# A change to a kernel

A Trainium2 kernel in raw Bass. Each change is traced through the code before it is run; then its result is given, and at the end why.

## The inputs

From the reference program:

~~~python
D_MODEL = 1024
BATCH = 1
SEQ = 1024
DEPTH = 1
DEC_BATCH = 8
DEC_SEQ = 4
PAST_LEN = 8192
PAGE_SIZE = 128
D_RG = D_MODEL
RG_BLOCKS = 8
RG_BLOCK_W = D_RG // RG_BLOCKS
RG_C = 8.0
CONV_W = 4
D_SSD = D_MODEL
SSD_HEAD_DIM = 64
SSD_HEADS = D_SSD // SSD_HEAD_DIM
SSD_GROUPS = 2
SSD_STATE = 128
SSD_CHUNK = 128
D_SSD_CONV = D_SSD + 2 * SSD_GROUPS * SSD_STATE
D_XA = D_MODEL
MEM_HEADS = 4
MEM_HEAD_DIM = D_XA // MEM_HEADS
N_MEM = 256
D_MIX = D_RG + D_SSD + D_XA
IN_SIZES = (D_RG, D_RG, D_SSD_CONV, D_SSD, SSD_HEADS, D_XA, D_XA)
D_IN = sum(IN_SIZES)
DEEPNORM_ALPHA = (2 * DEPTH) ** 0.25
DEEPNORM_BETA = (8 * DEPTH) ** -0.25
LN_EPS = 1e-5
RMS_EPS = 1e-5
kernel_name = 'hymba_style_rglru_ssd_memxattn_step'
~~~

The reference program's inputs, by name, type and shape:

~~~text
x_prompt: float32 [1, 1024, 1024]
x_sample: float32 [8, 4, 1024]
mem_prompt: float32 [1, 256, 1024]
state_rg_conv: float32 [1, 8, 3, 1024]
state_rg_h: float32 [1, 8, 1024]
state_ssd_conv: float32 [1, 8, 3, 1536]
state_ssd_h: float32 [1, 8, 16, 64, 128]
cache_mem_k: float32 [1, 8, 256, 4, 256]
cache_mem_v: float32 [1, 8, 256, 4, 256]
w_in: float32 [1, 1024, 6672]
rg_conv_w: float32 [1, 4, 1024]
rg_conv_b: float32 [1, 1024]
w_rg_a: float32 [1, 8, 128, 128]
b_rg_a: float32 [1, 1024]
w_rg_i: float32 [1, 8, 128, 128]
b_rg_i: float32 [1, 1024]
rg_lambda: float32 [1, 1024]
ssd_conv_w: float32 [1, 4, 1536]
ssd_conv_b: float32 [1, 1536]
ssd_dt_bias: float32 [1, 16]
ssd_a_log: float32 [1, 16]
ssd_d: float32 [1, 16]
ssd_norm_g: float32 [1, 1024]
w_mem_k: float32 [1, 1024, 1024]
w_mem_v: float32 [1, 1024, 1024]
w_out: float32 [1, 3072, 1024]
ln_g: float32 [1, 1024]
ln_b: float32 [1, 1024]
~~~

## The kernel

This version passes the check below. Parts that the changes do not touch are left out, as marked.

~~~python
from contextlib import ExitStack
import concourse.bass as bass
from concourse import mybir
import numpy as np
F32 = mybir.dt.float32
F32R = mybir.dt.float32r
ALU = mybir.AluOpType
ACT = mybir.ActivationFunctionType
AX = mybir.AxisListType
P = 128
D = 1024
NT = D // P
SEQ, NB, DS = 1024, 8, 4
ST = NB * DS
T = SEQ + ST
# ... lines 16 to 20 left out
XBC = 12
NG, HG, HD, NS = 2, 8, 64, 128
NH = NG * HG
Q = 128
NC = SEQ // Q
MH, MD, NM = 4, 256, 256
NTT = (T + P - 1) // P
ALPHA = 2.0 ** 0.25
EPS = 1e-5
UNIT = 1024
RAW, SLOTS = 3, 5
D_BCAST, D_TURN = 10, 13
STEPS = 2 * NC + NG
AHEAD = SLOTS - 1
PARTS = 4
U_RG = 0
# ... lines 37 to 46 stand in the diff
J_RG = 0
J_DT = J_RG + 2 * NT
J_XBC = J_DT + 1
J_Z = J_XBC + XBC
J_Q = J_Z + NT
J_XG = J_Q + NT
IN_SHAPES = dict(
    xT=(P, NT, T), x_tok=(T, D), memT=(P, NT, NM), w_stream=(UNITS, P, UNIT), w_dt=(P, NT, NH),
    rg_par=(P, NT, 8), rg_state=(P, NT, NB * K1), rg_h0=(P, NT, NB), w_rg=(NT, P, 2, P),
    ssd_par=(P, XBC, 5), ssd_state=(P, XBC, NB * K1), head_par=(NH, 2), chan_par=(P, NT, 2),
    h0T=(NB, P, D), cache_k=(NB, P, NT, NM), cache_v=(NB, P, 2, D), ln=(2, D),
    c_ident=(P, P), c_mask=(P, P), c_smask=(ST, ST), c_sel=(48, NH), c_keep=(NH, Q + ST), c_batch=(ST, NB),
)
OUT_SHAPES = dict(
# ... lines 61 to 65 left out
        self.eng, self.sem, self.n = eng, sem, 0
# ... lines 67 to 75 left out
def hybrid_step(nc, A, O):
    with ExitStack() as top:
        sem_names = {}
        def sem(name):
            s = top.enter_context(nc.semaphore(name))
            sem_names[name] = s
            return s
        def sb(stack, name, shape, dt=F32):
            return stack.enter_context(nc.sbuf_tensor(name, shape, dt))
        xh = sb(top, "xh", [P, NT, T], F32R)
        xl = sb(top, "xl", [P, NT, T], F32R)
        mix = sb(top, "mix", [P, NT, T])
        wraw = sb(top, "wraw", [P, RAW, UNIT])
        whi = sb(top, "whi", [P, SLOTS, UNIT], F32R)
        wlo = sb(top, "wlo", [P, SLOTS, UNIT], F32R)
        ident = sb(top, "ident", [P, P])
# ... lines 92 to 102 stand in the diff
        s_maskr = sb(cg, "s_maskr", [P, P], F32R)
        s_smaskr = sb(cg, "s_smaskr", [ST, ST], F32R)
        c_par = sb(cg, "c_par", [P, XBC, 5])
        c_state = sb(cg, "c_state", [P, XBC, NB * K1])
        d_hp = sb(cg, "d_hp", [NH, 4])
        with ExitStack() as c:
# ... lines 109 to 120 left out
            r_u = sb(c, "r_u", [P, PADW + 1])
            r_th = sb(c, "r_th", [P, PADW + 1])
            r_v = sb(c, "r_v", [P, PADW + 1])
# ... lines 124 to 159 stand in the diff
                c_edge = sb(c, "c_edge", [P, XBC, 27])
                c_xpad = sb(c, "c_xpad", [P, PADW + 1])
                c_y = sb(c, "c_y", [P, 2, PADW + 1])
                c_t = sb(c, "c_t", [P, PADW + 1])
            k_h = sb(cs, "k_h", [P, D])
            k_L = sb(cs, "k_L", [P, 2, HG, Q])
            k_EA = sb(cs, "k_EA", [P, 4, Q])
            k_xs = sb(cs, "k_xs", [P, 2, HG, HD])
            k_xd = sb(cs, "k_xd", [P, 2, HG, HD])
            k_bt = sb(cs, "k_bt", [P, 2, Q])
            e_EA = sb(cs, "e_EA", [P, NG, 4, ST])
            e_bt = sb(cs, "e_bt", [ST, NG, NS])
            e_bm = sb(cs, "e_bm", [ST, 2, NS])
            e_y = sb(cs, "e_y", [P, 4, DS])
        e_h = wraw[:, 0:2, :]
# ... lines 175 to 185 stand in the diff
                a_mx = sb(c, "a_mx", [P, 2, MH])
                a_sm = sb(c, "a_sm", [P, 2, MH])
                b_q = sb(c, "b_q", [P, NT, NB * (ST + DS)])
                b_kv = sb(c, "b_kv", [P, 2, 2 * D])
                b_p = sb(c, "b_p", [ST, MH, NM])
                b_pt = sb(c, "b_pt", [P, NT, ST])
# ... lines 192 to 197 stand in the diff
        lo_done = sem("lo_done")
        proj_ready = sem("proj_ready")
        proj_evac = sem("proj_evac")
        gate_tanh = sem("gate_tanh")
        gate_used = sem("gate_used")
# ... lines 203 to 209 left out
        stored = sem("stored")
# ... lines 211 to 214 left out
        mix_hi, mix_lo = sem("mix_hi"), sem("mix_lo")
        out_ready, out_added = sem("out_ready"), sem("out_added")
        part_in = [sem(f"part_in{i}") for i in range(PARTS)]
        part_out = [sem(f"part_out{i}") for i in range(PARTS)]
        ln_in, ln_var, ln_std = sem("ln_in"), sem("ln_var"), sem("ln_std")
        d_in, d_hi, d_lo, d_last, d_decay = sem("d_in"), sem("d_hi"), sem("d_lo"), sem("d_last"), sem("d_decay")
        d_acum_ready, d_exp, d_diag, d_bcast, d_turned = (sem("d_acum_ready"), sem("d_exp"), sem("d_diag"), sem("d_bcast"),
# ... lines 222 to 229 stand in the diff
        k_zero, k_xt, k_m, k_yd, k_hd = sem("k_zero"), sem("k_xt"), sem("k_m"), sem("k_yd"), sem("k_hd")
        k_dec, k_hm = sem("k_dec"), sem("k_hm")
        e_b, e_hm = sem("e_b"), sem("e_hm")
        e_st, e_hd = sem("e_st"), sem("e_hd")
        hs_in = [sem(f"hs_in{i}") for i in range(2)]
        hs_out = [sem(f"hs_out{i}") for i in range(2)]
# ... lines 236 to 243 stand in the diff
        b_in = [sem("b_in0"), sem("b_in1")]
        b_q_ready, b_used, b_m, b_e, b_n, b_t, b_te = (sem("b_q_ready"), sem("b_used"), sem("b_m"), sem("b_e"),
                                                       sem("b_n"), sem("b_t"), sem("b_te"))
        out_banks = ((3, 4, 5, 6), ((0, 1), (2, 3), (4, 5)), (0, 1, 2, 3))
        def unit_used(n):
            for first, s in ((U_ORG, 0), (U_OSSD, 1), (U_OXA, 2)):
                if first <= n < first + 8:
                    half, j = (n - first) // 4, (n - first) % 4
# ... lines 252 to 271 stand in the diff
            eng.drain().then_inc(phase_done, 1)
            enter_after(eng, name)
        def part_source(n):
            s, half, tt = n // (2 * NTT), n % (2 * NTT) // NTT, n % NTT
            rows = slice(tt * P, min(T, tt * P + P))
            cols = slice(0, D) if s == 2 and half else slice(512 * half, 512 * half + 512)
            return (A["x_tok"] if s == 0 else scratch)[rows, cols]
# ... lines 279 to 281 left out
        def step_shape(e):
            return (ST, NC) if e < 2 else (Q, (e - 2) // 2)
        block = top.enter_context(nc.Block())
        @block.sync
        def _(sp):
            def load_units(a, b):
                for n in range(a, b):
                    if n >= RAW:
                        sp.wait_ge(*split_ready(n - RAW))
                    sp.dma_start(wraw[:, n % RAW, :], A["w_stream"][n]).then_inc(unit_landed[n % RAW], 16)
            sp.dma_start(mix[:, 0, :], A["xT"][:, 0, :]).then_inc(x_in[0], 16)
            load_units(0, 1)
            for k in range(1, NT):
                sp.dma_start(mix[:, k, :], A["xT"][:, k, :]).then_inc(x_in[k], 16)
            sp.dma_start(r_par[:], A["rg_par"]).then_inc(rpar_in, 16)
            sp.dma_start(r_state[:], A["rg_state"]).then_inc(rpar_in, 16)
            sp.dma_start(r_h0[:], A["rg_h0"]).then_inc(rpar_in, 16)
            sp.dma_start(ident[:], A["c_ident"]).then_inc(ident_in, 16)
            for dst, src in ((d_w[:], A["w_dt"].rearrange("p k h -> p (k h)")), (d_hp[:, 0:2], A["head_par"]),
                             (s_cp[:], A["chan_par"]), (s_bat[:], A["c_batch"]), (c_par[:], A["ssd_par"]),
                             (c_state[:], A["ssd_state"])):
                sp.dma_start(dst, src).then_inc(dw_in, 16)
            load_units(1, RAW)
            for i in range(NT):
                if i >= 2:
                    sp.wait_ge(rg_gates, 6 * (i - 1))
                sp.dma_start(r_w[:, i % 2, :], A["w_rg"][i].rearrange("p a c -> p (a c)")).then_inc(rw_in[i % 2], 16)
# ... lines 309 to 311 left out
            for dst, src in ((d_keep[:], A["c_keep"]), (d_c1[:], A["c_mask"]), (d_c2[:], A["c_smask"]),
                             (d_c3[:], A["c_sel"])):
                sp.dma_start(dst, src).then_inc(d_in, 16)
            load_units(U_ORG + AHEAD, U_Z + AHEAD)
            for n in range(U_Z + AHEAD - RAW, U_Z + AHEAD):
                sp.wait_ge(*split_ready(n))
            def load_state(b):
                sp.dma_start(e_h[:, b % 2, :], A["h0T"][b]).then_inc(hs_in[b % 2], 16)
            def store_state(b):
                sp.wait_ge(e_hd, NG * (b + 1))
                sp.dma_start(O["h_sample"][b], e_h[:, b % 2, :]).then_inc(hs_out[b % 2], 16)
            load_state(0)
            load_state(1)
            for b in range(2, NB):
                store_state(b - 2)
                sp.wait_ge(hs_out[b % 2], 16 * (b // 2))
                load_state(b)
            store_state(NB - 2)
# ... lines 330 to 345 stand in the diff
                src = A["cache_k"][n] if n < NB else A["cache_v"][n - NB]
                sp.dma_start(b_kv[:, n % 2, :], src.rearrange("p a c -> p (a c)")).then_inc(b_in[n % 2], 16)
            load_cache(0)
            load_cache(1)
            load_units(U_Q + AHEAD, U_XG + AHEAD)
            for n in range(2, NB + 2):
                load_cache(n)
            for k in range(NT - 2):
                load_units(U_XG + AHEAD + k, U_XG + AHEAD + k + 1)
                load_cache(NB + 2 + k)
            load_units(U_XG + AHEAD + NT - 2, UNITS)
            sp.wait_ge(stored, 96)
        @block.gpsimd
        def _(pool):
            def lo_units(a, b):
                for n in range(a, b):
                    pool.wait_ge(hi_done, n + 1)
                    nc.gpsimd.tensor_tensor(wlo[:, n % SLOTS, :], wraw[:, n % RAW, :],
                                            whi[:, n % SLOTS, :].bitcast(F32), ALU.subtract).then_inc(lo_done, 1)
# ... lines 365 to 384 left out
            pool.wait_ge(*split_ready(U_Z + AHEAD - 1))
            for e in range(STEPS):
# ... lines 387 to 395 left out
                decayed_x(e)
                if e > 2:
# ... lines 398 to 417 stand in the diff
        @block.tensor
        def _(pe):
            mm = nc.tensor.matmul
            def split_product(out, lh, ll, rh, rl, first, last):
                mm(out, lh, rh, start=first, stop=False)
                mm(out, lh, rl, start=False, stop=False)
                return mm(out, ll, rh, start=False, stop=last)
            def project(j, wh, wl, m, bank_free):
                for c in range(3):
                    bank_free(c)
# ... lines 428 to 434 left out
                    last.then_inc(proj_ready, 1)
            def project_unit(j, n, bank_free):
                pe.wait_ge(*split_ready(n))
                project(j, whi[:, n % SLOTS, :], wlo[:, n % SLOTS, :], P, bank_free)
            def project_all(j, n, tiles, freed, before):
                for k in range(tiles):
                    def bank_free(c):
                        if k >= 2:
                            pe.wait_ge(freed, before + 3 * (k - 2) + c + 1)
                    project_unit(j + k, n + k, bank_free)
            def out_project(s, base, after_step=lambda n: None):
                banks = out_banks[s]
                def products(n, j, last_pair):
                    half, tt = n // NTT % 2, n % NTT
                    m = min(P, T - tt * P)
                    if tt == 0:
                        pe.wait_ge(*split_ready(base + 4 * half + j))
                    for k in (2 * j, 2 * j + 1):
                        u = (base + 4 * half + j) % SLOTS
# ... lines 454 to 460 stand in the diff
                for n in range(2 * NTT * s, 2 * NTT * (s + 1)):
                    tt = n % NTT
                    def begin(n):
                        pe.wait_ge(mix_lo, n + 1)
# ... lines 465 to 481 left out
            for i in range(NT):
# ... lines 483 to 485 left out
                def g_bank_free(c):
                    if i:
                        pe.wait_ge(gate_used, 3 * (i - 1) + c + 1)
# ... lines 489 to 589 left out
            for e in range(STEPS):
                before_scan(e)
                if e:
# ... lines 593 to 599 stand in the diff
                    pe.wait_ge(z_const, 1)
                    for g in range(NG):
                        pe.wait_ge(z_ssd, 3 * g + 3)
                        for tt in range(NTT):
                            m = min(P, T - tt * P)
                            last = mm(bank[0:m, 6, g * NTT + tt:g * NTT + tt + 1], z_ss[:, g, tt * P:tt * P + m],
                                      z_one[:, 0:1], start=True, stop=True)
# ... lines 607 to 634 stand in the diff
                pe.wait_ge(a_n, t + 1)
                if t:
# ... lines 637 to 683 left out
            for k in range(NT):
                def bank_free(c):
                    if k >= 2:
                        pe.wait_ge(gate_used, 6 * NT + 3 * (k - 2) + c + 1)
# ... lines 688 to 702 left out
        def _(act):
# ... lines 704 to 706 left out
            def hi_units(upto):
                for n in range(his[0], min(upto, UNITS)):
                    act.wait_ge(unit_landed[n % RAW], 16 * (n // RAW + 1))
                    if n >= SLOTS:
                        act.wait_ge(*unit_used(n - SLOTS))
                    fn(whi[:, n % SLOTS, :], wraw[:, n % RAW, :], ACT.Copy).then_inc(hi_done, 1)
                his[0] = max(his[0], min(upto, UNITS))
            def evac(j, c, dst):
                act.wait_ge(proj_ready, 3 * j + c + 1)
                fn(dst[:, CW * c:CW * c + CW], bank[:, 3 * (j % 2) + c, 0:CW], ACT.Copy).then_inc(proj_evac, 1)
            def evac_padded(j, c, dst):
                act.wait_ge(proj_ready, 3 * j + c + 1)
                src = bank[:, 3 * (j % 2) + c, 0:CW]
                if c < 2:
                    fn(dst[:, K1 + CW * c:K1 + CW * c + CW], src, ACT.Copy).then_inc(proj_evac, 1)
                else:
                    fn(dst[:, K1 + CW * c:K1 + SEQ], src[:, 0:LP], ACT.Copy)
                    fn(padded_samples(dst)[:, :, K1:], src[:, LP:CW].rearrange("p (b i) -> p b i", i=DS),
                       ACT.Copy).then_inc(proj_evac, 1)
            def gate_thirds(j, dst):
                for c in range(3):
                    act.wait_ge(proj_ready, 3 * j + c + 1)
# ... lines 729 to 731 left out
                fn(e, e, ACT.Exp).then_inc(sp_act, 1)
            def softplus_log(turn, w, lw):
# ... lines 734 to 740 stand in the diff
                    back = (2 * NTT,) if s < 2 or n % (2 * NTT) < NTT else (2 * NTT, NTT)
                    for b in back if s else ():
                        act.wait_ge(part_out[(n - b) % PARTS], 16 * ((n - b) // PARTS + 1))
                    src = part_source(n)
                    act.dma_start(part[0:src.shape[0], n % PARTS, 0:src.shape[1]], src).then_inc(part_in[n % PARTS], 16)
                def store(n):
                    act.wait_ge(out_added, n + 1)
                    if part_source(n).shape[1] == D:
# ... lines 749 to 751 left out
                    dst = O["y"][tt * P:tt * P + src.shape[0]] if src.shape[1] == D else (
                        scratch[tt * P:tt * P + src.shape[0], 512 * (n // NTT % 2):512 * (n // NTT % 2) + 512])
                    act.dma_start(dst, part[0:src.shape[0], n % PARTS, 0:src.shape[1]]).then_inc(part_out[n % PARTS], 16)
                n0 = 2 * NTT * s
                load(n0)
                if s == 2:
                    act.dma_start(o_ln[:].rearrange("p a b -> p (a b)"),
                                  A["ln"].rearrange("a b -> (a b)").partition_broadcast(P)).then_inc(ln_in, 16)
                for n in range(n0, n0 + 2 * NTT + 1):
                    q = n - n0
                    if q < 2 * NTT:
# ... lines 763 to 769 stand in the diff
                        act.wait_ge(ln_var, q - NTT)
                        fn(o_mv[0:m, 2:3], o_mv[0:m, 1:2], ACT.Sqrt, bias=o_mv[0:m, 3:4]).then_inc(ln_std, 1)
# ... lines 772 to 777 left out
                hi_units(base + 12)
                for i in range(PARTS):
                    act.wait_ge(part_out[i], 16 * len([n for n in range(n0 + 2 * NTT) if n % PARTS == i]))
            for k in range(NT):
                act.wait_ge(x_in[k], 16)
                fn(xh[:, k, :], mix[:, k, :], ACT.Copy).then_inc(x_hi, 1)
# ... lines 784 to 787 left out
            fn(d_wh[:], d_w[:], ACT.Copy).then_inc(d_hi, 1)
# ... lines 789 to 791 left out
            fn(identr[:], ident[:], ACT.Copy).then_inc(ident_r, 1)
# ... lines 793 to 818 left out
            act.dma_start(O["rg_edge"], r_edge[:]).then_inc(stored, 16)
            act.dma_start(O["rg_last"], r_last[:]).then_inc(stored, 16)
            act.wait_ge(stored, 32)
            end_phase(act, "R")
            def ssd_prelude(q):
                if q == 0:
# ... lines 825 to 830 left out
                    act.wait_ge(mix_lo, 2)
                    for c in range(3):
                        act.wait_ge(proj_ready, 3 * J_DT + c + 1)
# ... lines 834 to 839 left out
                if q == 7:
                    act.wait_ge(d_acum_ready, NC + 1)
                    fn(s_acs[0:NH, :], d_acum[:], ACT.Copy).then_inc(d_hi, 1)
                    act.wait_ge(d_last, 1)
                    fn(d_el[:], d_al[:], ACT.Exp).then_inc(d_exp, 1)
                if q == 8:
                    act.wait_ge(d_rows, 1)
                    fn(d_ts[32:48, :], d_da[:], ACT.Exp).then_inc(d_decay, 1)
            out_steps(0, U_ORG, ssd_prelude)
            end_phase(act, "O0")
            for k in range(XBC):
                if k:
                    act.wait_ge(c_conv, k)
# ... lines 853 to 855 left out
                act.wait_ge(c_conv, k + 1)
                if k:
                    act.wait_ge(c_out, k)
                fn(c_t[:, K1:PADW], c_y[:, k % 2, K1:PADW], ACT.Tanh).then_inc(c_tanh, 1)
            act.dma_start(O["ssd_edge"], c_edge[:]).then_inc(stored, 16)
            act.wait_ge(stored, 48)
            end_phase(act, "C")
            for e in range(STEPS):
# ... lines 864 to 872 left out
                if e >= 3:
                    act.wait_ge(k_yd, e)
# ... lines 875 to 891 stand in the diff
                    act.wait_ge(z_sum, 1)
                    act.wait_ge(z_const, 2)
                    sums = bank[:, 6, 0:NG * NTT].rearrange("p (g t) -> p g t", g=NG)
# ... lines 895 to 916 stand in the diff
                hi_units(U_Q + k + 5)
            def exps(src, mx, sm, dst, ready):
# ... lines 919 to 924 left out
            for t in range(NC):
# ... lines 926 to 932 left out
                fn(a_pt[:].rearrange("p (a b) i -> p a (b i)", a=2), bank[:, 2:4, :], ACT.Copy).then_inc(a_te, 1)
            act.wait_ge(b_m, 1)
            exps(lambda h: bank[0:ST, 6 + h // 2, (h % 2) * NM:(h % 2 + 1) * NM], b_mx, b_sm, b_p, b_e)
            for k in range(NT):
# ... lines 937 to 939 left out
                hi_units(U_XG + k + 5)
                if k == 0:
# ... lines 942 to 947 stand in the diff
        def _(dve):
            own = Steps(dve, dve_step)
            tt_, ts_, stt = nc.vector.tensor_tensor, nc.vector.tensor_scalar, nc.vector.scalar_tensor_tensor
# ... lines 951 to 956 left out
            def softplus_end(turn, z, e, w, lw, out):
                dve.wait_ge(sp_act, 2 * turn + 2)
                for step in (lambda: stt(w, w, -1.0, e, ALU.add, ALU.subtract),
# ... lines 960 to 976 left out
            def gate_thirds(j, n, buf, kept=None):
                for c in range(3):
                    dve.wait_ge(gate_tanh, 3 * n + c + 1)
                    cols = slice(CW * c, CW * c + CW)
                    if c == 2 and kept is not None:
                        own.did(stt(kept, buf[:, SEQ:T], 1.0, bank[:, 3 * (j % 2) + c, LP:CW], ALU.add, ALU.mult))
                        cols = slice(CW * c, SEQ)
                    stt(buf[:, cols], buf[:, cols], 1.0, bank[:, 3 * (j % 2) + c, 0:cols.stop - cols.start], ALU.add,
                        ALU.mult).then_inc(gate_used, 1)
# ... lines 986 to 992 stand in the diff
                for n in range(n0, n0 + 2 * NTT + 1):
# ... lines 994 to 1001 stand in the diff
                    r = n - 1
                    if r == n0:
                        before_first()
                    m = min(P, T - r % NTT * P)
                    full = s == 2 and r - n0 >= NTT
                    dve.wait_ge(out_ready, r + 1)
                    dve.wait_ge(part_in[r % PARTS], 16 * (r // PARTS + 1))
                    row = part[0:m, r % PARTS, :]
                    half = row[:, 512:D] if full else row[:, 0:512]
                    bk = banks[r % len(banks)]
                    if s == 0:
                        last = stt(half, half, ALPHA, bank[0:m, bk, :], ALU.mult, ALU.add)
# ... lines 1014 to 1017 left out
                    else:
                        last = tt_(half, half, bank[0:m, bk, :], ALU.add)
# ... lines 1020 to 1024 left out
                    own.did(nc.vector.bn_stats(o_st[0:m, 0, :], row[:, 0:512]))
                    own.did(nc.vector.bn_stats(o_st[0:m, 1, :], row[:, 512:D]))
                    own.settle()
                    nc.vector.bn_aggr(o_mv[0:m, 0:2], o_st[0:m].rearrange("p a b -> p (a b)")).then_inc(ln_var, 1)
                    dve.wait_ge(ln_std, r - n0 - NTT + 1)
                    own.did(nc.vector.reciprocal(o_mv[0:m, 2:3], o_mv[0:m, 2:3]))
# ... lines 1031 to 1040 stand in the diff
            dve.wait_ge(d_hi, 1)
            tt_(d_wl[:], d_w[:], d_wh[:].bitcast(F32), ALU.subtract).then_inc(d_lo, 1)
            dve.wait_ge(rpar_in, 48)
# ... lines 1044 to 1081 left out
            def ssd_prelude(q):
# ... lines 1083 to 1098 left out
                elif q == 6:
# ... lines 1100 to 1108 left out
                    copy(d_al[:, NC:16], sample(d_acum)[:, :, DS - 1]).then_inc(d_last, 1)
                elif q == 7:
# ... lines 1111 to 1121 left out
                    tt_(d_dg, ident[0:NH, 0:NH].unsqueeze(1).to_broadcast([NH, 16, NH]),
                        d_el[:].unsqueeze(2).to_broadcast([NH, 16, NH]), ALU.mult).then_inc(d_diag, 1)
# ... lines 1124 to 1135 left out
            def finish_xbc(k):
                dve.wait_ge(c_tanh, k + 1)
# ... lines 1138 to 1140 left out
                stt(sample(dst), padded_samples(c_t)[:, :, K1:], 1.0, padded_samples(y)[:, :, K1:], ALU.add,
                    ALU.mult).then_inc(c_out, 1)
            for k in range(XBC):
                if k:
                    dve.wait_ge(c_conv, k)
# ... lines 1146 to 1155 left out
            def decays(e):
# ... lines 1157 to 1177 left out
                tt_(L, L, bank[0:q, 1, P:P + q].unsqueeze(1).to_broadcast([q, HG, q]), ALU.mult).then_inc(k_m, 1)
                if e >= 2:
# ... lines 1180 to 1182 left out
                    tt_(h, h, bank[:, 6, :], ALU.add).then_inc(e_hd, 1)
            def finish_step(e):
# ... lines 1185 to 1201 left out
                if e >= 2:
# ... lines 1203 to 1205 left out
                    tt_(h, h, bank[:, 6, :], ALU.add).then_inc(k_hd, 1)
# ... lines 1207 to 1211 left out
            end_phase(dve, "K")
            nc.vector.memset(z_one[:, 0:1], 1.0).then_inc(z_const, 1)
            nc.vector.memset(z_one[:, 1:2], EPS).then_inc(z_const, 1)
            def channel_gain(k):
                dve.wait_ge(z_sqd, k + 1)
                ts_(mix[:, k, :], mix[:, k, :], s_cp[:, k, 1:2], None, ALU.mult).then_inc(z_g, 1)
# ... lines 1218 to 1223 stand in the diff
            end_phase(dve, "Z")
            def inverse_rms():
                dve.wait_ge(z_std, 2)
                own.did(nc.vector.reciprocal(z_r[:, :, 0:NC], z_r[:, :, 0:NC]))
                own.did(nc.vector.reciprocal(z_r[0:ST, :, NC:NTT], z_r[0:ST, :, NC:NTT]))
# ... lines 1229 to 1240 stand in the diff
            copy(b_q[:].rearrange("p t (b j) -> p t b j", j=ST + DS)[:, :, :, 0:DS],
                 mix[:, :, SEQ:T].rearrange("p t (b i) -> p t b i", i=DS)).then_inc(b_q_ready, 1)
            def attn_out(t):
                dve.wait_ge(a_o, t + 1)
                copy(mix[:, :, t * P:(t + 1) * P].rearrange("p (a b) i -> p a b i", a=2),
                     bank[:, 4:6, :].rearrange("p a (b i) -> p a b i", i=P)).then_inc(a_od, 1)
            def maxima(out, scores, ready):
                own.did(nc.vector.tensor_reduce(out.rearrange("p (a b) -> p a b", a=2),
                                                scores.rearrange("p a (b m) -> p a b m", m=NM), AX.X, ALU.max))
                own.settle()
                ts_(out, out, -(MD ** -0.5), None, ALU.mult).then_inc(ready, 1)
            for t in range(NC):
# ... lines 1253 to 1259 left out
                tt_(a_p, a_p, a_sm[:, t % 2, :].unsqueeze(2).to_broadcast([P, MH, NM]), ALU.mult).then_inc(a_n, 1)
# ... lines 1261 to 1266 left out
            tt_(b_p[:], b_p[:], b_sm[:].unsqueeze(2).to_broadcast([ST, MH, NM]), ALU.mult).then_inc(b_n, 1)
            for k in range(NT):
                gate_thirds(J_XG + k, 2 * NT + k, a_row, b_g[:, k, :])
                stt(mix[:, k, 0:SEQ], mix[:, k, 0:SEQ], 0.5, a_row[:, 0:SEQ], ALU.mult, ALU.mult).then_inc(gate_mixed, 1)
# ... lines 1271 to 1277 left out
OFFSETS = dict(rg_x=0, rg_gate=D, xbc=2 * D, z=2 * D + XBC * P, dt=3 * D + XBC * P, q=3 * D + XBC * P + NH)
# ... lines 1279 to 1282 left out
def lay_out(i):
    w_in, w_out, w_k, w_v = i["w_in"][0], i["w_out"][0], i["w_mem_k"][0], i["w_mem_v"][0]
    def channel_unit(w, c):
        return w[:, c:c + P].reshape(NT, P, P).transpose(1, 0, 2).reshape(P, UNIT)
    def token_unit(w, half, j):
        return w[2 * P * j:2 * P * (j + 1), 512 * half:512 * half + 512].reshape(2, P, 512).transpose(1, 0, 2).reshape(P, UNIT)
    stream = []
    for t in range(NT):
# ... lines 1291 to 1300 stand in the diff
    x_tok = np.concatenate([i["x_prompt"][0], i["x_sample"].reshape(ST, D)])
    f = np.float32
    upper = np.arange(P)[None, :] >= np.arange(P)[:, None]
    same = np.arange(ST)[:, None] // DS == np.arange(ST)[None, :] // DS
    keep = np.ones((NH, Q + ST), f)
    keep[:, 0] = 0
    keep[:, Q::DS] = 0
# ... lines 1308 to 1330 left out
def kernel(**inputs):
# ... lines 1332 to 1335 left out
    A = {k: nc.dram_tensor(f"in_{k}", s, F32, kind="ExternalInput").ap() for k, s in IN_SHAPES.items()}
    O = {k: nc.dram_tensor(f"out_{k}", s, F32, kind="ExternalOutput").ap() for k, s in OUT_SHAPES.items()}
# ... lines 1338 to 1351 left out
~~~

## The check

Each version is built for the chip and then run in the instruction-level simulator with its race detector on. The run must end, and the outputs must be finite and agree with the reference within bounds. A version can fail by a data race, a semaphore race, a deadlock, NaN or inf, wrong values, a read of memory that it has not written, or a refusal by the build. The simulator fills memory that was never written with NaN and refuses most reads of bytes that still belong to an earlier tile. The race detector takes semaphore waits and drains, with what follows from them, as order. Queue order serves between TensorE's matmuls and transposes, except in the row-tile case below; on another engine it does not order a compute instruction's write after an earlier compute instruction's read, whatever the distance. It also counts as data races, when nothing orders them, two engines on one PSUM bank and 32-partition quadrant, reads included; two matmuls from different row tiles of one tiling mode into one bank and quadrant; and two Pool instructions in which different Q7 cores both read or both write the same 16 partitions, the cores being counted from each operand's start partition. A wait on an engine's compute instruction covers its earlier compute instructions. Most reads of SBUF or PSUM bytes last written under another tensor's name are refused, padding included.

## Change 1, to the kernel above

~~~diff
--- before.py
+++ after.py
@@ -37,10 +37,8 @@
 U_ORG = U_RG + 2 * NT
 U_XBC = U_ORG + 8
 U_Z = U_XBC + XBC
-U_OSSD = U_Z + NT
-U_WK = U_OSSD + 8
-U_WV = U_WK + NT
-U_Q = U_WV + 8
+U_OSSD = U_Z + 3 * NT
+U_Q = U_OSSD + 8
 U_XG = U_Q + NT
 U_OXA = U_XG + NT
 UNITS = U_OXA + 8
@@ -92,11 +90,11 @@
         identr = sb(top, "identr", [P, P], F32R)
         bank = top.enter_context(nc.psum_tensor("bank", [P, 8, 512], F32))
         scratch = nc.dram_tensor("partial", [T, D], F32, kind="Internal").ap()
+        s_cp = sb(top, "s_cp", [P, NT, 2])
         cg = top.enter_context(ExitStack())
         s_acs = sb(cg, "s_acs", [48, T], F32R)
         s_tok = sb(cg, "s_tok", [P, NTT, 48])
         s_dec = sb(cg, "s_dec", [P, 16, NH])
-        s_cp = sb(cg, "s_cp", [P, NT, 2])
         s_sel = sb(cg, "s_sel", [48, NH, HD], F32R)
         s_nsel = sb(cg, "s_nsel", [48, NH], F32R)
         s_bat = sb(cg, "s_bat", [ST, NB])
@@ -124,36 +122,22 @@
             r_a = sb(c, "r_a", [P, PADW + 1])
             r_t = sb(c, "r_t", [P, PADW + 1])
             r_g = sb(c, "r_g", [P, T])
-        with ExitStack() as co:
-            o_mh = sb(co, "o_mh", [P, 2, NT, P], F32R)
-            o_ml = sb(co, "o_ml", [P, 2, NT, P], F32R)
-            with ExitStack() as ca:
-                o_half = sb(ca, "o_half", [P, PARTS, D // 2])
-                with ExitStack() as c:
-                    d_ts = sb(c, "d_ts", [48, T])
-                    d_da = sb(c, "d_da", [NH, T])
-                    d_acum = sb(c, "d_acum", [NH, T])
-                    d_keep = sb(c, "d_keep", [NH, Q + ST])
-                    d_al = sb(c, "d_al", [NH, 16])
-                    d_el = sb(c, "d_el", [NH, 16])
-                    d_lw = sb(c, "d_lw", [NH, T])
-                    d_dg = d_lw[:, 0:16 * NH].rearrange("p (a b) -> p a b", b=NH)
-                    d_ones = d_lw[:, 16 * NH:16 * NH + P]
-                    d_c1 = sb(c, "d_c1", [P, P])
-                    d_c2 = sb(c, "d_c2", [ST, ST])
-                    d_c3 = sb(c, "d_c3", [48, NH])
-                z_ss = sb(ca, "z_ss", [P, NG, T])
-                z_r = sb(ca, "z_r", [P, NG, NTT])
-                z_one = sb(ca, "z_one", [P, 2])
-                with ExitStack() as c:
-                    z_t = sb(c, "z_t", [P, T])
-                    z_sq = sb(c, "z_sq", [P, T])
-                m_raw = sb(ca, "m_raw", [P, NT, NM])
-            with ExitStack() as c:
-                o_full = sb(c, "o_full", [P, PARTS, D])
-                o_ln = sb(c, "o_ln", [P, 2, D])
-                o_st = sb(c, "o_st", [P, 2, 6])
-                o_mv = sb(c, "o_mv", [P, 4])
+        with ExitStack() as c:
+            o_mh0 = sb(c, "o_mh0", [P, 2, NT, P], F32R)
+            o_ml0 = sb(c, "o_ml0", [P, 2, NT, P], F32R)
+            o_part0 = sb(c, "o_part0", [P, PARTS, D // 2])
+            d_ts = sb(c, "d_ts", [48, T])
+            d_da = sb(c, "d_da", [NH, T])
+            d_acum = sb(c, "d_acum", [NH, T])
+            d_keep = sb(c, "d_keep", [NH, Q + ST])
+            d_al = sb(c, "d_al", [NH, 16])
+            d_el = sb(c, "d_el", [NH, 16])
+            d_lw = sb(c, "d_lw", [NH, T])
+            d_dg = d_lw[:, 0:16 * NH].rearrange("p (a b) -> p a b", b=NH)
+            d_ones = d_lw[:, 16 * NH:16 * NH + P]
+            d_c1 = sb(c, "d_c1", [P, P])
+            d_c2 = sb(c, "d_c2", [ST, ST])
+            d_c3 = sb(c, "d_c3", [48, NH])
         with ExitStack() as cs:
             bc = sb(cs, "bc", [P, 4, T])
             with ExitStack() as c:
@@ -175,11 +159,15 @@
         e_xd = wraw[0:ST, 2, :].rearrange("p (g h d) -> p g h d", g=NG, h=HG)
         cg.close()
         with ExitStack() as cx:
-            kT = sb(cx, "kT", [P, NT, NM])
-            vm = sb(cx, "vm", [P, 2, D])
+            with ExitStack() as c:
+                kT = sb(c, "kT", [P, NT, NM])
+                vm = sb(c, "vm", [P, 2, D])
+            o_part2 = sb(cx, "o_part2", [P, PARTS, D])
+            m_raw = vm[:].rearrange("p a (k m) -> p (a k) m", m=NM)
             with ExitStack() as c:
                 m_h = sb(c, "m_h", [P, NT, NM], F32R)
                 m_l = sb(c, "m_l", [P, NT, NM], F32R)
+                z_t = sb(c, "z_t", [P, T])
             with ExitStack() as c:
                 a_row = sb(c, "a_row", [P, T])
                 a_pt = sb(c, "a_pt", [P, NT, Q])
@@ -192,6 +180,19 @@
                 b_mx = sb(c, "b_mx", [ST, MH])
                 b_sm = sb(c, "b_sm", [ST, MH])
                 b_g = sb(c, "b_g", [P, NT, ST])
+            o_mh1 = sb(cx, "o_mh1", [P, 2, NT, P], F32R)
+            o_ml1 = sb(cx, "o_ml1", [P, 2, NT, P], F32R)
+            with ExitStack() as c:
+                o_part1 = sb(c, "o_part1", [P, PARTS, D // 2])
+                z_ss = sb(c, "z_ss", [P, NG, T])
+                z_r = sb(c, "z_r", [P, NG, NTT])
+                z_one = sb(c, "z_one", [P, 2])
+                z_sq = sb(c, "z_sq", [P, T])
+            with ExitStack() as c:
+                o_ln = sb(c, "o_ln", [P, 2, D])
+                o_st = sb(c, "o_st", [P, 2, 6])
+                o_mv = sb(c, "o_mv", [P, 4])
+        o_mh, o_ml, o_part = (o_mh0, o_mh1, o_mh1), (o_ml0, o_ml1, o_ml1), (o_part0, o_part1, o_part2)
         a_p = a_row[:, 0:MH * NM].rearrange("p (h m) -> p h m", h=MH)
         unit_landed = [sem(f"unit_landed{i}") for i in range(RAW)]
         hi_done = sem("hi_done")
@@ -222,8 +223,7 @@
                                                     sem("d_turned"))
         d_rows, dw_in, d_free = sem("d_rows"), sem("dw_in"), sem("d_free")
         out_unit = sem("out_unit")
-        lo_dve = sem("lo_dve")
-        c_in, c_conv, c_tanh, c_out = sem("c_in"), sem("c_conv"), sem("c_tanh"), sem("c_out")
+        c_conv, c_tanh, c_out = sem("c_conv"), sem("c_tanh"), sem("c_out")
         k_turned, k_bcast, k_seg = sem("k_turned"), sem("k_bcast"), sem("k_seg")
         k_y, k_st = sem("k_y"), sem("k_st")
         k_exp, k_ea = sem("k_exp"), sem("k_ea")
@@ -236,8 +236,8 @@
         z_const, z_sqd, z_ssd, z_sum, z_std, z_rinv, z_g = (sem("z_const"), sem("z_sqd"), sem("z_ssd"), sem("z_sum"),
                                                             sem("z_std"), sem("z_rinv"), sem("z_g"))
         ln_norm, ln_done = sem("ln_norm"), sem("ln_done")
-        m_in, m_hid, m_lod, kt_ready, kt_evac, v_ready = (sem("m_in"), sem("m_hid"), sem("m_lod"), sem("kt_ready"),
-                                                          sem("kt_evac"), sem("v_ready"))
+        m_in, m_hid, m_lod, kt_ready, kt_evac = sem("m_in"), sem("m_hid"), sem("m_lod"), sem("kt_ready"), sem("kt_evac")
+        v_unit, v_evac = sem("v_unit"), sem("v_evac")
         a_s, a_m, a_e, a_n, a_t, a_te, a_o, a_od = (
             sem("scores_ready"), sem("max_ready"), sem("exp_ready"), sem("probs_ready"), sem("probs_turned"),
             sem("turned_evac"), sem("attn_ready"), sem("attn_evac"))
@@ -252,20 +252,18 @@
                     return (out_ready, NTT * (2 * s + half + 1)) if j == 3 else (out_unit, 3 * (2 * s + half) + j + 1)
             if n < U_ORG:
                 return proj_ready, 3 * (J_RG + n - U_RG + 1)
+            if n < U_Z:
+                return proj_ready, 3 * (J_XBC + n - U_XBC + 1)
             if n < U_OSSD:
-                return proj_ready, 3 * (J_XBC + n - U_XBC + 1)
-            if n < U_WV:
-                return kt_ready, n - U_WK + 1
-            if n < U_Q:
-                return v_ready, (n - U_WV) // 4 + 1
+                k, i = (n - U_Z) // 3, (n - U_Z) % 3
+                if i == 0:
+                    return proj_ready, 3 * (J_Z + k + 1)
+                return (kt_ready, 2 * k + i) if k < 4 else (v_unit, 2 * (k - 4) + i)
             return proj_ready, 3 * (J_Q + n - U_Q + 1)
         phases = {name: i + 1 for i, name in enumerate(
-            ("R", "O0", "C", "K", "Z", "O1", "M", "X", "O2"))}
-        lo_by_dve = range(U_WK + AHEAD, U_Q)
+            ("R", "O0", "C", "K", "Z", "O1", "X", "O2"))}
         def split_ready(n):
-            if n in lo_by_dve:
-                return lo_dve, n - lo_by_dve[0] + 1
-            return lo_done, n + 1 - (len(lo_by_dve) if n >= U_Q else 0)
+            return lo_done, n + 1
         def enter_after(eng, name):
             eng.wait_ge(phase_done, 3 * phases[name])
         def end_phase(eng, name):
@@ -330,16 +328,17 @@
             store_state(NB - 1)
             sp.wait_ge(k_hd, 2 * NC)
             sp.dma_start(O["h_prompt"], k_h[:]).then_inc(stored, 16)
+            enter_after(sp, "K")
+            sp.dma_start(m_raw, A["memT"]).then_inc(m_in, 16)
             for i in range(2):
                 sp.wait_ge(hs_out[i], 16 * NB // 2)
             load_units(U_Z + AHEAD, U_OSSD + AHEAD)
-            enter_after(sp, "Z")
-            sp.wait_ge(z_ssd, 6)
-            sp.dma_start(m_raw[:], A["memT"]).then_inc(m_in, 16)
+            sp.wait_ge(kt_evac, NT)
+            sp.dma_start(O["mem_kT"], kT[:]).then_inc(stored, 16)
+            sp.wait_ge(v_evac, 2)
+            sp.dma_start(O["mem_v"], vm[:]).then_inc(stored, 16)
             load_units(U_OSSD + AHEAD, U_Q + AHEAD)
-            enter_after(sp, "M")
-            sp.dma_start(O["mem_kT"], kT[:]).then_inc(stored, 16)
-            sp.dma_start(O["mem_v"], vm[:]).then_inc(stored, 16)
+            enter_after(sp, "O1")
             def load_cache(n):
                 if n >= 2:
                     sp.wait_ge(b_used, n - 1)
@@ -398,20 +397,19 @@
                     decay_prompt_state(e - 1)
             decay_prompt_state(STEPS - 1)
             for k in range(NT):
-                lo_units(U_Z + AHEAD + k, U_Z + AHEAD + k + 1)
+                lo_units(U_Z + AHEAD + 3 * k, U_Z + AHEAD + 3 * k + 3)
                 if k % 4:
                     pool.wait_ge(z_sqd, k + 1)
                     if k % 4 > 1:
                         pool.wait_ge(z_ssd, k - 1 - k // 4)
                     nc.gpsimd.tensor_tensor(z_ss[:, k // 4, :], z_ss[:, k // 4, :], z_sq[:], ALU.add).then_inc(z_ssd, 1)
-            lo_units(U_Z + AHEAD + NT, lo_by_dve[0])
-            lo_units(U_Q, UNITS)
+            lo_units(U_OSSD + AHEAD, UNITS)
             pool.wait_ge(ln_in, 16)
             for r in range(NTT):
                 m = min(P, T - r * P)
                 n = 5 * NTT + r
                 pool.wait_ge(ln_norm, r + 1)
-                row = o_full[0:m, n % PARTS, :]
+                row = o_part[2][0:m, n % PARTS, :]
                 nc.gpsimd.tensor_tensor(row, row, o_ln[0:m, 0, :], ALU.mult).then_inc(ln_done, 1)
                 pool.wait_ge(ln_done, 2 * r + 1)
                 nc.gpsimd.tensor_tensor(row, row, o_ln[0:m, 1, :], ALU.add).then_inc(ln_done, 1)
@@ -454,7 +452,7 @@
                         wc = slice((k % 2) * 512, (k % 2) * 512 + 512)
                         bk = banks[n % len(banks)]
                         o = bank[0:m, bk[k // 4] if s == 1 else bk, :]
-                        last = split_product(o, o_mh[:, n % 2, k, 0:m], o_ml[:, n % 2, k, 0:m], whi[:, u, wc],
+                        last = split_product(o, o_mh[s][:, n % 2, k, 0:m], o_ml[s][:, n % 2, k, 0:m], whi[:, u, wc],
                                              wlo[:, u, wc], k in ((0, 4) if s == 1 else (0,)),
                                              k in ((3, 7) if s == 1 else (7,)))
                     return last
@@ -593,7 +591,39 @@
                     finish_step(e - 1)
             finish_step(STEPS - 1)
             end_phase(pe, "K")
-            project_all(J_Z, U_Z, NT, gate_used, 3 * NT)
+            def memory_keys(t, n):
+                if t >= 2:
+                    pe.wait_ge(kt_evac, t - 1)
+                for k in range(NT):
+                    if t == 0 and k % 4 == 0:
+                        pe.wait_ge(m_lod, k // 4 + 1)
+                    last = split_product(bank[:, 6 + t % 2, 0:NM], whi[:, n % SLOTS, k * P:(k + 1) * P],
+                                         wlo[:, n % SLOTS, k * P:(k + 1) * P], m_h[:, k, :], m_l[:, k, :],
+                                         k == 0, k == NT - 1)
+                last.then_inc(kt_ready, 1)
+            def memory_values(half, j, n):
+                if j == 0:
+                    pe.wait_ge(*((v_evac, 1) if half else (kt_evac, NT)))
+                for mt in range(2):
+                    for k in (2 * j, 2 * j + 1):
+                        wc = slice((k % 2) * 512, (k % 2) * 512 + 512)
+                        last = split_product(bank[:, 6 + mt, :], m_h[:, k, mt * P:(mt + 1) * P],
+                                             m_l[:, k, mt * P:(mt + 1) * P], whi[:, n % SLOTS, wc],
+                                             wlo[:, n % SLOTS, wc], k == 0, k == NT - 1)
+                last.then_inc(v_unit, 1)
+            for k in range(NT):
+                def bank_free(c):
+                    if k >= 2:
+                        pe.wait_ge(gate_used, 3 * NT + 3 * (k - 2) + c + 1)
+                project_unit(J_Z + k, U_Z + 3 * k, bank_free)
+                for i in range(2):
+                    n = U_Z + 3 * k + 1 + i
+                    pe.wait_ge(*split_ready(n))
+                    if k < 4:
+                        memory_keys(2 * k + i, n)
+                    else:
+                        v = 2 * (k - 4) + i
+                        memory_values(v // 4, v % 4, n)
             end_phase(pe, "Z")
             def square_sums(n):
                 if n == 2 * NTT:
@@ -607,28 +637,6 @@
                     last.then_inc(z_sum, 1)
             out_project(1, U_OSSD, square_sums)
             end_phase(pe, "O1")
-            for t in range(NT):
-                u = (U_WK + t) % SLOTS
-                pe.wait_ge(*split_ready(U_WK + t))
-                if t >= 4:
-                    pe.wait_ge(kt_evac, t - 3)
-                for k in range(NT):
-                    if t == 0 and k % 4 == 0:
-                        pe.wait_ge(m_lod, k // 4 + 1)
-                    last = split_product(bank[:, t % 4, 0:NM], whi[:, u, k * P:(k + 1) * P], wlo[:, u, k * P:(k + 1) * P],
-                                         m_h[:, k, :], m_l[:, k, :], k == 0, k == NT - 1)
-                last.then_inc(kt_ready, 1)
-            for half in range(2):
-                pe.wait_ge(*split_ready(U_WV + 4 * half + 3))
-                for mt in range(2):
-                    for k in range(NT):
-                        u = (U_WV + 4 * half + k // 2) % SLOTS
-                        wc = slice((k % 2) * 512, (k % 2) * 512 + 512)
-                        last = split_product(bank[:, 4 + 2 * half + mt, :], m_h[:, k, mt * P:(mt + 1) * P],
-                                             m_l[:, k, mt * P:(mt + 1) * P], whi[:, u, wc], wlo[:, u, wc],
-                                             k == 0, k == NT - 1)
-                last.then_inc(v_ready, 1)
-            end_phase(pe, "M")
             project_all(J_Q, U_Q, NT, proj_evac, 3 * (NT + 1 + XBC))
             pe.wait_ge(proj_evac, 3 * (NT + 1 + XBC + NT))
             def turn(t):
@@ -734,7 +742,7 @@
                 act.wait_ge(sp_dve, 2 * turn + 2)
                 fn(lw, w, ACT.Ln).then_inc(sp_act, 1)
             def out_steps(s, base, after_step=lambda n: None):
-                part = o_full if s == 2 else o_half
+                part, mh = o_part[s], o_mh[s]
                 def load(n):
                     if n >= PARTS:
                         act.wait_ge(part_out[n % PARTS], 16 * (n // PARTS))
@@ -763,7 +771,7 @@
                         m = min(P, T - n % NTT * P)
                         if n >= 2:
                             act.wait_ge(out_ready, n - 1)
-                        fn(o_mh[:, n % 2, :, 0:m], mix[:, :, n % NTT * P:n % NTT * P + m], ACT.Copy).then_inc(mix_hi, 1)
+                        fn(mh[:, n % 2, :, 0:m], mix[:, :, n % NTT * P:n % NTT * P + m], ACT.Copy).then_inc(mix_hi, 1)
                     hi_units(base + (5 if q < NTT - 1 else 8 if q <= NTT else 9 if q < 2 * NTT - 1 else 12))
                     if s == 2 and q > NTT:
                         m = min(P, T - (n - 1) % NTT * P)
@@ -875,17 +883,33 @@
                 fn(k_EA[:] if e >= 2 else e_EA[:, e], bank[:, 7, 0:4 * q].rearrange("p (t i) -> p t i", t=4),
                    ACT.Exp).then_inc(k_ea, 1)
             end_phase(act, "K")
+            act.wait_ge(stored, 64)
             for k in range(NT):
                 if k:
                     act.wait_ge(gate_mixed, NT + k)
                 gate_thirds(J_Z + k, z_t)
-                hi_units(U_Z + k + 5)
+                if k == 0:
+                    act.wait_ge(m_in, 16)
+                    for h in (0, 4):
+                        fn(m_h[:, h:h + 4, :], m_raw[:, h:h + 4, :], ACT.Copy).then_inc(m_hid, 1)
+                hi_units(U_Z + 3 * k + 6)
                 act.wait_ge(gate_mixed, NT + k + 1)
                 if k % 4 > 1:
                     act.wait_ge(z_ssd, k - 1 - k // 4)
                 if k == 5:
                     act.wait_ge(z_ssd, 3)
                 fn(z_sq[:] if k % 4 else z_ss[:, k // 4, :], mix[:, k, :], ACT.Square).then_inc(z_sqd, 1)
+                for i in range(2):
+                    if k < 4:
+                        act.wait_ge(kt_ready, 2 * k + i + 1)
+                        fn(kT[:, 2 * k + i, :], bank[:, 6 + i, 0:NM], ACT.Copy).then_inc(kt_evac, 1)
+                    hi_units(U_Z + 3 * k + 7 + i)
+                if k in (5, 7):
+                    half = (k - 5) // 2
+                    act.wait_ge(v_unit, 4 * (half + 1))
+                    for mt in range(2):
+                        last = fn(vm[:, mt, 512 * half:512 * half + 512], bank[:, 6 + mt, :], ACT.Copy)
+                    last.then_inc(v_evac, 1)
             end_phase(act, "Z")
             def deviations(q):
                 if q == 0:
@@ -895,22 +919,8 @@
                     fn(z_r[:, :, 0:NC], sums[:, :, 0:NC], ACT.Sqrt, scale=1.0 / (4 * P), bias=z_one[:, 1:2]).then_inc(z_std, 1)
                     fn(z_r[0:ST, :, NC:NTT], sums[0:ST, :, NC:NTT], ACT.Sqrt, scale=1.0 / (4 * P),
                        bias=z_one[0:ST, 1:2]).then_inc(z_std, 1)
-            act.wait_ge(stored, 64)
             out_steps(1, U_OSSD, deviations)
             end_phase(act, "O1")
-            act.wait_ge(m_in, 16)
-            for k in (0, 4):
-                fn(m_h[:, k:k + 4, :], m_raw[:, k:k + 4, :], ACT.Copy).then_inc(m_hid, 1)
-            for t in range(NT):
-                act.wait_ge(kt_ready, t + 1)
-                fn(kT[:, t, :], bank[:, t % 4, 0:NM], ACT.Copy).then_inc(kt_evac, 1)
-                hi_units(U_WK + t + 5)
-            for half in range(2):
-                act.wait_ge(v_ready, half + 1)
-                for mt in range(2):
-                    fn(vm[:, mt, 512 * half:512 * half + 512], bank[:, 4 + 2 * half + mt, :], ACT.Copy)
-                hi_units(U_WV + (8 if half == 0 else 12))
-            end_phase(act, "M")
             for k in range(NT):
                 for c in range(3):
                     evac(J_Q + k, c, mix[:, k, :])
@@ -942,6 +952,7 @@
                     act.wait_ge(b_t, 1)
                     fn(b_pt[:].rearrange("p a b -> p (a b)"), bank[:, 7, 0:NT * ST], ACT.Copy).then_inc(b_te, 1)
             end_phase(act, "X")
+            act.wait_ge(stored, 96)
             out_steps(2, U_OXA)
             end_phase(act, "O2")
         @block.vector
@@ -986,7 +997,7 @@
                 dve.wait_ge(gate_used, 3 * n + 3)
             def out_steps(s, after_step=lambda q: None, before_first=lambda: None):
                 n0 = 2 * NTT * s
-                part = o_full if s == 2 else o_half
+                part, mh = o_part[s], o_mh[s]
                 banks = out_banks[s]
                 if s == 2:
                     own.did(nc.vector.memset(o_mv[:, 3:4], EPS))
@@ -994,8 +1005,8 @@
                     if n < n0 + 2 * NTT:
                         m = min(P, T - n % NTT * P)
                         dve.wait_ge(mix_hi, n + 1)
-                        tt_(o_ml[:, n % 2, :, 0:m], mix[:, :, n % NTT * P:n % NTT * P + m],
-                            o_mh[:, n % 2, :, 0:m].bitcast(F32), ALU.subtract).then_inc(mix_lo, 1)
+                        tt_(o_ml[s][:, n % 2, :, 0:m], mix[:, :, n % NTT * P:n % NTT * P + m],
+                            mh[:, n % 2, :, 0:m].bitcast(F32), ALU.subtract).then_inc(mix_lo, 1)
                     if n == n0:
                         after_step(-1)
                         continue
@@ -1031,10 +1042,6 @@
                     own.settle()
                     ts_(row, row, o_mv[0:m, 0:1], o_mv[0:m, 2:3], ALU.subtract, ALU.mult).then_inc(ln_norm, 1)
                     dve.wait_ge(ln_norm, r - 5 * NTT + 1)
-            def lo_unit(n):
-                dve.wait_ge(hi_done, n + 1)
-                tt_(wlo[:, n % SLOTS, :], wraw[:, n % RAW, :], whi[:, n % SLOTS, :].bitcast(F32),
-                    ALU.subtract).then_inc(lo_dve, 1)
             for k in range(NT):
                 dve.wait_ge(x_hi, k + 1)
                 tt_(xl[:, k, :], mix[:, k, :], xh[:, k, :].bitcast(F32), ALU.subtract).then_inc(x_lo, 1)
@@ -1218,6 +1225,12 @@
             for k in range(NT):
                 gate_thirds(J_Z + k, NT + k, z_t)
                 stt(mix[:, k, :], mix[:, k, :], 0.5, z_t[:], ALU.mult, ALU.mult).then_inc(gate_mixed, 1)
+                if k == 0:
+                    dve.wait_ge(stored, 64)
+                    for h in (0, 4):
+                        dve.wait_ge(m_hid, h // 4 + 1)
+                        tt_(m_l[:, h:h + 4, :], m_raw[:, h:h + 4, :], m_h[:, h:h + 4, :].bitcast(F32),
+                            ALU.subtract).then_inc(m_lod, 1)
                 if k:
                     channel_gain(k - 1)
             channel_gain(NT - 1)
@@ -1229,12 +1242,6 @@
                 own.settle()
             out_steps(1, before_first=inverse_rms)
             end_phase(dve, "O1")
-            for k in (0, 4):
-                dve.wait_ge(m_hid, k // 4 + 1)
-                tt_(m_l[:, k:k + 4, :], m_raw[:, k:k + 4, :], m_h[:, k:k + 4, :].bitcast(F32), ALU.subtract).then_inc(m_lod, 1)
-            for n in lo_by_dve:
-                lo_unit(n)
-            end_phase(dve, "M")
             own.did(nc.vector.memset(b_q[:], 0.0))
             own.settle()
             dve.wait_ge(proj_evac, 3 * (NT + 1 + XBC + NT))
@@ -1291,10 +1298,10 @@
         stream += [channel_unit(w_in, OFFSETS["rg_x"] + t * P), channel_unit(w_in, OFFSETS["rg_gate"] + t * P)]
     stream += [token_unit(w_out[0:D], h, j) for h in range(2) for j in range(4)]
     stream += [channel_unit(w_in, OFFSETS["xbc"] + t * P) for t in range(XBC)]
-    stream += [channel_unit(w_in, OFFSETS["z"] + t * P) for t in range(NT)]
+    memory = [channel_unit(w_k, t * P) for t in range(NT)] + [token_unit(w_v, h, j) for h in range(2) for j in range(4)]
+    for t in range(NT):
+        stream += [channel_unit(w_in, OFFSETS["z"] + t * P)] + memory[2 * t:2 * t + 2]
     stream += [token_unit(w_out[D:2 * D], h, j) for h in range(2) for j in range(4)]
-    stream += [channel_unit(w_k, t * P) for t in range(NT)]
-    stream += [token_unit(w_v, h, j) for h in range(2) for j in range(4)]
     stream += [channel_unit(w_in, OFFSETS["q"] + t * P) for t in range(NT)]
     stream += [channel_unit(w_in, OFFSETS["xa_gate"] + t * P) for t in range(NT)]
     stream += [token_unit(w_out[2 * D:3 * D], h, j) for h in range(2) for j in range(4)]
~~~

### Trace

1. The diff, hunk by hunk.
- Constants: `U_Z` = 16+8+12 = 36, `U_OSSD` = 36+24 = 60, `U_Q` = 68; `UNITS` is unchanged.
- `s_cp` moves from `cg` to `top`.
- O0 gets its own `o_mh0`, `o_ml0`, `o_part0`.
- `cx`: `kT`, `vm` in an inner stack, then `o_part2`; `m_raw` becomes a view of `vm`; `z_t` sits beside `m_h`, `m_l`; new `o_mh1`, `o_ml1`, `o_part1`, `z_*`, `o_ln`.
- Semaphores: `lo_dve`, `c_in`, `v_ready` go; `v_unit`, `v_evac` come.
- `unit_used` covers triples (z, memory, memory); phase M goes; `split_ready` is `lo_done` only.
- SP: `m_raw` load after K; the `mem_kT` and `mem_v` stores now stand between two `load_units` calls.
- Pool: three lo units per k.
- PE: key and value products inside Z, banks 6 and 7; the M block goes.
- ACT: `stored` 64 at the start of Z, `m_h` copy, `kT` and `vm` evacuation, new `hi_units` bounds, `stored` 96 before O2.
- DVE: `m_l` at k = 0; `lo_unit` goes.
- `lay_out`: the stream is interleaved.

2. Stream order against indices. Unit 36+3k is z tile k; 36+3k+1 and +2 are `memory[2k]`, `memory[2k+1]`. For k < 4 these are key tiles t = 2k+i; for k ≥ 4, v = 2(k−4)+i with half v//4 and j v%4. PE uses the same numbers. `unit_used(37)` gives `kt_ready` 1, `unit_used(38)` gives 2, `unit_used(59)` gives k = 7, remainder 2, `v_unit` 8. The counts agree with the increments.

3. Space. `top` holds 3×33792 + 12288 + 2×20480 + 2×512 + 64 = 155712 bytes per partition. The largest `cx` moment is 16384 + (4224+4096+64+9216+16384+4096+1024+32+1024 = 40160) = 56544, total 212256. The Trainium skill (SBUF — State Buffer) gives about 208 KiB usable, 212992 bytes. The growth over the passing version at that moment is the 64 bytes of `s_cp`. The Z and O1 moment is 16384+16384+8192+8448+72+8+4224 = 53712, smaller. It fits.

4. Overlaps, taking freed stack bytes as reused, offsets from the end of `s_cp`. `cg` sums to 13216, `bc` runs to 30112, `k_h` covers 30112 to 34208. New layout: `kT` 0, `vm` 8192, `m_h` 16384, `m_l` 24576, `z_t` 32768. Do `m_l` and `z_t` get written while the `h_prompt` store still reads `k_h`? ACT has `act.wait_ge(stored, 64)` before its first `z_t` write and DVE has `dve.wait_ge(stored, 64)` before `m_l`; DVE's `z_t` writes follow `gate_tanh`. Closed. The `m_raw` DMA lands over `cg` and `bc` bytes after `enter_after(sp, "K")`. Pool's accesses in K are in left-out lines and are not judged.

5. Can 64 on `stored` be met by another increment? Values 32 and 48 are waited for by ACT, `h_prompt` gives 64. The `mem_kT` store follows `kt_evac` 8, which comes from ACT after its wait and, through `kt_ready` and `m_lod`, after DVE's wait. Only one DMA can supply 64.

6. `vm` over `m_raw`. The DMA writes under the name `vm`, and ACT and DVE read it under that name after `m_in` 16 (DVE through `m_hid`). ACT overwrites it at k = 5 after `v_unit` 4, which follows PE's waits on `m_lod` 1 and 2. Both readers are finished by then. The `m_h` and `m_l` writes have the same engines and types as the removed ones.

7. Banks 6 and 7. Key t writes bank 6 + t%2 after `kt_evac` t−1, the evacuation of t−2 from that bank; ACT reads bank 6+i after `kt_ready` 2k+i+1. Values half 0 waits `kt_evac` 8, half 1 waits `v_evac` 1. Each mt has its own bank, with `start` only at k = 0, so the two open groups do not clear each other's bits; the Trainium skill (PSUM — Partial Sum Buffer) limits the clearing to the one bank. The projections use banks 0 to 5. No conflict arises here.

8. The weight ring, first trips. Loading n needs `lo_done` for n−3; hi of n needs the landing and `unit_used(n−5)`; Pool trip k makes lo 40+3k to 42+3k.
- k = 0: PE uses 36 to 38. ACT does hi 40, 41 (needs `proj_ready` of unit 36), then 42 after `kt_ready` 1, then 43 after `kt_ready` 2; landing 43 needs lo 40, Pool's first.
- k = 1: ACT does hi 44, the square (`z_sqd` 2), hi 45, 46. Pool makes lo 43 to 45 and then `z_ssd` 1, which ACT needs at k = 2. All are available.

9. Middle trip, k = 5. ACT does hi 56, 57, 58; 58 needs `unit_used(53)` = `v_unit` 4 and lo 55 from Pool trip 5. Then `v_evac` becomes 1 and PE's k = 6 values proceed. The ring still turns.

10. Last trip, k = 7. ACT calls `hi_units(U_Z + 3 * k + 6)` = 63 (unit 62), then `hi_units(U_Z + 3 * k + 7 + i)` = 64 (unit 63) and 65 (unit 64). Only after that loop come `act.wait_ge(v_unit, 8)`, the copies and `last.then_inc(v_evac, 1)` to 2. Is unit 64 loaded by then? SP runs `load_units(U_Z + AHEAD, U_OSSD + AHEAD)`, units 40 to 63, then `sp.wait_ge(kt_evac, NT)`, then `sp.wait_ge(v_evac, 2)`, and only afterwards `load_units(U_OSSD + AHEAD, U_Q + AHEAD)`, which starts at 64. For n = 64 ACT waits `unit_landed[1]` ≥ 16×(21+1) = 352. Slot 1 has received units 1, 4, …, 61, which is 21 loads, 336; the state loads into `wraw` count on `hs_in`. ACT waits for unit 64, SP waits for `v_evac` 2, and that increment stands behind ACT's wait in ACT's own stream. No other instruction increments `v_evac` or `unit_landed[1]`. The cycle holds on every schedule, and PE and DVE then stop in `end_phase` Z for lack of ACT's increment.

11. Remaining places. `o_mh1`, `o_ml1`, `o_part1` reuse `m_h`, `m_l`, `z_t` after the Z barrier. `b_kv` loads follow `enter_after(sp, "O1")`, and ACT waits for all `part_out` before ending O1. `o_part2` over `kT` and `vm` follows `stored` 96 and the X barrier. The removed M block took `m_in`, `m_hid`, `m_lod`, `kt_ready`, `kt_evac` waits with it, and each reappears in Z. None of the later phases is reached.

12. Weighing. Steps 2 to 9 found no race, bad read or refusal before the last trip of Z in the printed lines. The cycle of step 10 between ACT's `unit_landed[1]` wait and SP's `v_evac` 2 wait is certain. The run is expected to stop there in a deadlock.

Verdict before the run: it deadlocks (chance of passing: 2 in 100).

### Result

The version deadlocked.

~~~text
DeadlockException: Deadlock detected!
simulate(): machine quiescent with 17 timeline(s) still parked — deadlock:
  core 0 I-10802: parked on SemWait { wait: SyncWait { sync_type: semaphore, id: 110, ant_name: Some("phase_done"), wait_mode: sem_ge_imm, wait_value: Some(15), wait_reg: None }, receive_overhead_ns: 11 }
  core 0 I-256: parked on SemWait { wait: SyncWait { sync_type: semaphore, id: 207, ant_name: Some("v_evac"), wait_mode: sem_ge_imm, wait_value: Some(2), wait_reg: None }, receive_overhead_ns: 0 }
  core 0 I-5360: parked on SemWait { wait: SyncWait { sync_type: semaphore, id: 110, ant_name: Some("phase_done"), wait_mode: sem_ge_imm, wait_value: Some(15), wait_reg: None }, receive_overhead_ns: 12 }
  core 0 I-669: parked on SemWait { wait: SyncWait { sync_type: semaphore, id: 103, ant_name: Some("hi_done"), wait_mode: sem_ge_imm, wait_value: Some(65), wait_reg: None }, receive_overhead_ns: 35 }
[cut]
~~~

## Trying a fix

Step 10 found this. SP is parked on `v_evac` 2, Pool on `hi_done` 65 (the lo of unit 64), and the two `phase_done` 15 lines are PE and DVE at the end of Z. ACT's own line is in the cut part. A repair has to load unit 64 before SP waits for `v_evac` 2.

~~~diff
--- before.py
+++ after.py
@@ -334,9 +334,9 @@
                 sp.wait_ge(hs_out[i], 16 * NB // 2)
             load_units(U_Z + AHEAD, U_OSSD + AHEAD)
+            load_units(U_OSSD + AHEAD, U_Q + AHEAD)
             sp.wait_ge(kt_evac, NT)
             sp.dma_start(O["mem_kT"], kT[:]).then_inc(stored, 16)
             sp.wait_ge(v_evac, 2)
             sp.dma_start(O["mem_v"], vm[:]).then_inc(stored, 16)
-            load_units(U_OSSD + AHEAD, U_Q + AHEAD)
             enter_after(sp, "O1")
             def load_cache(n):
~~~

Unit 64 now needs only the lo of unit 61, from Pool's last trip of Z, so ACT passes to `v_evac` 2. Loads up to 71 follow during O1, whose steps wait for neither store. `kT` and `vm` stay unwritten until `stored` 96 before O2, and the total remains 96. Space does not change. The remaining risk is a fault in O1, X or O2, which the deadlock kept from running, or in left-out lines. Chance of passing: 83 in 100.

The patched version passed the check.

The pass confirms that the reordered SP lines break the cycle and that no later phase fails the check; the patched version was not run on a chip. It is a cure. Both stores now wait behind unit 71, hence the lo of unit 68, so their overlap with Z is given up. "A repair has to load unit 64 before" is too strong: ACT could raise `v_evac` first. "Loads up to 71 follow during O1" is false: 64 to 66 need only Z's los.

## Why change 1 failed

The rule comes from the code: an engine parked on a wait cannot reach a later increment in its own stream. Before the change, `hi_units(U_Z + k + 5)` ended at 48, exactly `U_OSSD + AHEAD`, so Z asked for no unit that SP loads only after its next wait, `enter_after(sp, "Z")`. A chip would hang too, since the waits cannot be met on any schedule (not run).

The trace in hindsight. Step 10 decided it, and its numbers 65, 352 and 336 hold on a recount.

Step 4 rested on a guess that freed stack bytes are reused without padding, and on `K1` = 3, whose line is left out. It left Pool's accesses in K open. Step 10's "No other instruction increments" could not cover left-out lines for `unit_landed[1]`; `v_evac` is new in the change, so the diff shows its every use. The parked waits fit the claim.

The patched version moves one SP load call ahead of two stores and changes no allocation or bank. Its pass settles for the build and the simulator that the tensors of step 3 fit (not the exact sum or offsets), and that the overlaps of steps 4, 6 and 11 and the banks of step 7 raise no fault under that order. The trace named no second fault, and none showed.

To carry over. When a wait is put between two `load_units` calls of a weight ring, or the consumer's look-ahead is changed, compute the highest unit that the consumer waits for before the awaited increment, whether it supplies that increment itself or another engine does so only after it. Check that this unit lies below the first unit loaded after that wait.
